# A change to a kernel

A Trainium2 kernel in raw Bass. Each change is traced through the code before it is run; then its result is given, and at the end why.

## The inputs

From the reference program:

~~~python
D_MODEL = 1024
BATCH = 1
SEQ = 128
DEPTH = 2
DEC_BATCH = 1
DEC_SEQ = 1024
PAST_LEN = 128
GRID_W = 64
N_MIXERS = 2
N_DIFF_LAYERS = (DEPTH + 1) // 2
N_GQA_LAYERS = DEPTH // 2
DIFF_HEADS = 8
DIFF_HEAD_DIM = 64
DIFF_WIDTH = DIFF_HEADS * 2 * DIFF_HEAD_DIM
GQA_HEADS = 16
GQA_KV_HEADS = 4
GQA_GROUP = GQA_HEADS // GQA_KV_HEADS
GQA_HEAD_DIM = 64
GQA_Q_WIDTH = GQA_HEADS * GQA_HEAD_DIM
GQA_KV_WIDTH = GQA_KV_HEADS * GQA_HEAD_DIM
ROPE_DIM = 64
ROPE_THETA = 10000.0
D_FF = 2816
CONV_WIDTH = 3
Q_BLOCK = 128
NORM_EPS = 1e-6
N_MOD = 6
kernel_name = "hybrid_diffattn_gqa_convffn_dit_step"
_drawn_inputs = setup_inputs
def setup_inputs(seed: int = 0) -> dict:
    key = jax.random.key(seed)
    ks = jax.random.split(key, 25)
    nrm = lambda k, shape: jax.random.normal(k, shape, jnp.float32)
    dh2 = 2 * DIFF_HEAD_DIM
    return {
        "x_prompt": nrm(ks[0], (BATCH, SEQ, D_MODEL)),
        "x_sample": nrm(ks[1], (DEC_BATCH, DEC_SEQ, D_MODEL)),
        "cache_k_diff": nrm(ks[2], (DEC_BATCH, N_DIFF_LAYERS, DIFF_HEADS, PAST_LEN, dh2)),
        "cache_v_diff": nrm(ks[3], (DEC_BATCH, N_DIFF_LAYERS, DIFF_HEADS, PAST_LEN, dh2)),
        "cache_k_gqa": nrm(ks[4], (DEC_BATCH, N_GQA_LAYERS, GQA_KV_HEADS, PAST_LEN, GQA_HEAD_DIM)),
        "cache_v_gqa": nrm(ks[5], (DEC_BATCH, N_GQA_LAYERS, GQA_KV_HEADS, PAST_LEN, GQA_HEAD_DIM)),
        "c": nrm(ks[6], (DEC_BATCH, D_MODEL)),
        "c_ctx": nrm(ks[7], (D_MODEL,)),
        "mod_w": nrm(ks[8], (DEPTH, D_MODEL, N_MOD * D_MODEL)) * D_MODEL ** -0.5,
        "mod_b": nrm(ks[9], (DEPTH, N_MOD * D_MODEL)) * 0.02,
        "norm_attn": 1.0 + 0.05 * nrm(ks[10], (DEPTH, D_MODEL)),
        "norm_ffn": 1.0 + 0.05 * nrm(ks[11], (DEPTH, D_MODEL)),
        "w_qkv_diff": nrm(ks[12], (N_DIFF_LAYERS, D_MODEL, 3 * DIFF_WIDTH)) * D_MODEL ** -0.5,
        "w_o_diff": nrm(ks[13], (N_DIFF_LAYERS, DIFF_WIDTH, D_MODEL)) * DIFF_WIDTH ** -0.5,
        "lambda_diff": 0.1 * nrm(ks[14], (N_DIFF_LAYERS, 4, DIFF_HEAD_DIM)),
        "subln_diff": 1.0 + 0.05 * nrm(ks[15], (N_DIFF_LAYERS, dh2)),
        "w_qkv_gqa": nrm(ks[16], (N_GQA_LAYERS, D_MODEL, GQA_Q_WIDTH + 2 * GQA_KV_WIDTH)) * D_MODEL ** -0.5,
        "w_o_gqa": nrm(ks[17], (N_GQA_LAYERS, GQA_Q_WIDTH, D_MODEL)) * GQA_Q_WIDTH ** -0.5,
        "q_norm_gqa": 1.0 + 0.05 * nrm(ks[18], (N_GQA_LAYERS, GQA_HEAD_DIM)),
        "k_norm_gqa": 1.0 + 0.05 * nrm(ks[19], (N_GQA_LAYERS, GQA_HEAD_DIM)),
        "w_up": nrm(ks[20], (DEPTH, D_MODEL, 2 * D_FF)) * D_MODEL ** -0.5,
        "conv_w": nrm(ks[21], (DEPTH, CONV_WIDTH, 2 * D_FF)) * CONV_WIDTH ** -0.5,
        "conv_b": nrm(ks[22], (DEPTH, 2 * D_FF)) * 0.02,
        "w_down": nrm(ks[23], (DEPTH, D_FF, D_MODEL)) * D_FF ** -0.5,
        "final_norm": 1.0 + 0.05 * nrm(ks[24], (D_MODEL,)),
    }
def setup_inputs(seed=0):
    import zlib
    import numpy as np
    out = dict(_drawn_inputs(seed))
    spreads = {}
    factors = {'cache_k_gqa': 5.487, 'cache_v_gqa': 5.064, 'q_norm_gqa': 8.0, 'conv_b': 3.801}
    for name, (base, spread) in spreads.items():
        noise = np.random.default_rng([zlib.crc32(name.encode()), seed]).standard_normal(out[name].shape)
        drawn = base * np.exp(spread * noise) if base else spread * noise
        out[name] = __import__('jax').numpy.asarray(drawn.astype(out[name].dtype))
    for name, factor in factors.items():
        out[name] = (out[name] * factor).astype(out[name].dtype)
    return out
~~~

## The kernel

This version passes the check below. Parts that the changes do not touch are left out, as marked.

~~~python
from collections import namedtuple
from contextlib import ExitStack
import numpy as np
import concourse.bass as bass
from concourse import mybir
F32 = mybir.dt.float32
F32R = mybir.dt.float32r
ALU = mybir.AluOpType
ACT = mybir.ActivationFunctionType
AX = mybir.AxisListType
P = 128
D = 1024
# ... lines 13 to 22 left out
HEADS = 8
# ... lines 24 to 26 left out
QT = NS // P
# ... lines 28 to 45 left out
class Ring:
# ... lines 47 to 49 left out
        self.before, self.per_head, self.head = before, per_head, head
        self.index = 0 if head is None else head
    def bank(self, name):
        return WORK + (self.before + self.names[name]) % 2
    def earlier(self, name):
        return self.index * (self.per_head // 2) + (self.before + self.names[name]) // 2
    def done(self, name):
        return self.index * self.per_head + self.before + self.names[name] + 1
# ... lines 58 to 61 left out
    def wait_read(self, eng, free, name):
        eng.wait_ge(*self.read(free, name))
    def read(self, free, name):
        return free[self.bank(name)], self.earlier(name) + 1
# ... lines 66 to 83 left out
def build(nc, a):
# ... lines 85 to 87 left out
    with ctx:
        sb = lambda n, s, d=F32: ctx.enter_context(nc.sbuf_tensor(n, s, d))
        g.PS = ctx.enter_context(nc.psum_tensor("psum", [P, 8, 512], F32))
        g.ident = sb("ident", [P, P])
# ... lines 92 to 95 left out
        g.par = sb("par", [P, 5 * P])
        g.mod = sb("mod", [P, 2 * NMOD, 2])
        g.sc = sb("sc", [P, KC, 32])
        g.coef = sb("coef", [P, 4, KC, 2])
# ... lines 100 to 105 stand in the diff
        g.wl = sb("wl", [P, 2, KC, P], F32R)
        g.one = sb("one", [P, 1])
        g.oh_save = nc.dram_tensor("oh_save", [HEADS, P, T], F32, kind="Internal").ap()
        g.ol_save = nc.dram_tensor("ol_save", [HEADS, P, T], F32, kind="Internal").ap()
# ... lines 110 to 124 left out
def scope(g, name, sbufs, sems, shared=None, reused=False):
    s = ExitStack()
    held = {n: s.enter_context(g.nc.sbuf_tensor(f"{name}_{n}", shape, dt)) for n, (shape, dt) in sbufs.items()}
    for n in sems.split():
        if reused:
            held[n] = g.nc.alloc_semaphore(name=f"{name}_{n}")
        elif shared is None:
# ... lines 132 to 136 left out
    if reused:
# ... lines 138 to 146 left out
        last = product(pe, g.PS[:, bank, 0:NB], wh[:, k, :], wl[:, k, :], g.Hh[:, k, n * NB:(n + 1) * NB],
                       g.Hl[:, k, n * NB:(n + 1) * NB], k == 0, k == KC - 1)
# ... lines 149 to 162 left out
def first_out_weights_hi(g, act, b, layer, m):
    act.wait_ge((b.wo_in0, b.wo_in1)[m], 16 * OUT_DMAS[layer])
    act.activation(g.wh[:, m, :, :], g.wr[:, m, :, :], ACT.Copy).then_inc(b.wo_hi, 1)
def first_out_weights_lo(g, pool, b, m):
    pool.wait_ge(b.wo_hi, m + 1)
    pool.tensor_tensor(g.wl[:, m, :, :], g.wr[:, m, :, :], g.wh[:, m, :, :].bitcast(F32), ALU.subtract).then_inc(b.wo_lo, 1)
OUT_LOADS = 16 * 2 * (HEADS - 1)
def load_outputs(g, sp, b):
    for k in range(HEADS - 1):
        sp.dma_start(g.Hh[:, k, :].bitcast(F32), g.oh_save[k]).then_inc(b.o_in, 16)
        sp.dma_start(g.Hl[:, k, :].bitcast(F32), g.ol_save[k]).then_inc(b.o_in, 16)
def store_output(g, pool, b, h, p, last, y, start):
    t0, n = PAIRS[p]
    pieces = 2 * (len(PAIRS) * h + p)
    cols = slice(t0 * P, (t0 + n) * P)
    y = y[:, 0:n * P]
    if last:
        hi, lo = g.Hh[:, HEADS - 1, cols], g.Hl[:, HEADS - 1, cols]
    else:
        hi, lo = b.yh[:, 0:n * P], b.yl[:, 0:n * P]
        pool.wait_ge(b.y_out, 16 * pieces + 16)
    pool.tensor_tensor(hi, y, g.one[:, :].to_broadcast([P, n * P]), ALU.mult).then_inc(b.y_split, 1)
    pool.wait_ge(b.y_split, pieces + start + 1)
    pool.tensor_tensor(lo, y, hi.bitcast(F32), ALU.subtract).then_inc(b.y_split, 1)
    if not last:
        pool.wait_ge(b.y_split, pieces + start + 2)
        for save, part in ((g.oh_save, hi), (g.ol_save, lo)):
            pool.dma_start(save[bass.ds(h, 1), :, cols].rearrange("o p t -> (o p) t"), part.bitcast(F32)).then_inc(b.y_out, 16)
# ... lines 191 to 203 left out
class Norm:
    def __init__(self, g, b, index, which, order, stat_banks, full=None):
        self.g, self.b, self.index, self.which, self.order = g, b, index, which, order
# ... lines 207 to 213 left out
        self.full = full
# ... lines 215 to 230 left out
        done = sums_before(self.order, e)
# ... lines 232 to 245 left out
    def root(self, pool, n):
        pool.wait_ge(self.b.ms_d, self.n0 + n + 1)
        pool.tensor_tensor(self.b.r[:, n, :], self.b.ms[:, n, :], self.g.half[:, 0:3], ALU.pow).then_inc(self.b.r_d, 1)
    def spread(self, pe, n):
        pe.wait_ge(self.b.r_d, self.n0 + n + 1)
        for i in range(3):
            last = pe.matmul(self.g.PS[:, self.banks[n], i * P:(i + 1) * P], self.b.r[:, n, i:i + 1].to_broadcast([P, P]),
                             self.g.ident[:, :], start=True, stop=True)
        last.then_inc(self.b.bc, 1)
# ... lines 255 to 291 left out
        last = dve.tensor_tensor(
            g.mod[:, 16 * s:16 * s + 16, cond].rearrange("p (j k) -> p j k", j=4),
            src.rearrange("p (k j c) -> p c j k", k=4, j=4)[:, cond],
            g.par[:, PC_MB + 16 * s:PC_MB + 16 * s + 16].rearrange("p (j k) -> p j k", j=4), ALU.add)
# ... lines 296 to 301 left out
        last = dve.scalar_tensor_tensor(g.coef[:, i, :, cond], g.mod[:, sc:sc + KC, cond], 1.0, g.par[:, w:w + KC], ALU.add, ALU.mult)
    return last
def phase_input(g):
    nc, a, PS = g.nc, g.a, g.PS
# ... lines 306 to 317 left out
    with stack, nc.Block() as block:
        @block.sync
        def _(sp):
# ... lines 321 to 339 left out
            sp.dma_start(b.lrow[:, :, :].rearrange("p a d -> p (a d)"),
                         a.lambda_diff.rearrange("l a d -> (l a d)").partition_broadcast(P)).then_inc(b.lam_in, 16)
# ... lines 342 to 377 left out
        def _(pool):
            pool.memset(b.rows[:, :, :], 0.0).then_inc(b.zeroed, 1)
            pool.memset(g.ident[:, :], 0.0).then_inc(b.const, 1)
# ... lines 381 to 451 left out
        def _(dve):
# ... lines 453 to 466 left out
            def guard(n):
                dve.wait_ge(b.x_sq, 3 * n + 3)
                dve.tensor_scalar(b.ms[:, n, :], b.ss[:, 3 * n:3 * n + 3], 1.0 / D, EPS, ALU.mult, ALU.add).then_inc(b.ms_d, 1)
# ... lines 470 to 488 left out
def phase_trunk(g, layer):
    nc, PS = g.nc, g.PS
# ... lines 491 to 510 left out
    with stack, nc.Block() as block:
# ... lines 512 to 758 left out
        def _(dve):
            def conv(i, j, step):
# ... lines 761 to 765 left out
                if step == 0:
                    dve.wait_ge(b.up_out, 4 * i + j + 1)
                    dve.tensor_scalar(c, u[:, 0:PADT], tap(0), bias, ALU.mult, ALU.add).then_inc(b.conv, 1)
                else:
                    dve.wait_ge(b.conv, n + step)
                    dve.scalar_tensor_tensor(c, u[:, step:step + PADT], tap(step), c, ALU.mult, ALU.add).then_inc(b.conv, 1)
            def mult(i, j):
                dve.wait_ge(b.conv, 3 * (4 * i + j) + 3)
                dve.wait_ge(b.silu, 2 * i + j // 2 + 1)
                dve.tensor_tensor(b.c[:, j, :], b.c[:, j - 1, :], b.c[:, j, :], ALU.mult).then_inc(b.prod, 1)
# ... lines 776 to 849 left out
def phase_final(g):
    nc, a, PS = g.nc, g.a, g.PS
# ... lines 852 to 854 left out
    y_out = [b.y_out0, b.y_out1]
    with stack, nc.Block() as block:
        @block.tensor
        def _(pe):
            for t in range(TT):
                if t >= 4:
                    pe.wait_ge(b.y_d, t - 3)
# ... lines 862 to 868 left out
        def _(act):
            act.dma_start(b.w[:, :], a.final_norm.partition_broadcast(P)).then_inc(b.w_in, 16)
# ... lines 871 to 876 left out
        def _(pool):
            for t in range(TT):
                pool.wait_ge(b.ms_d, t + 1)
                pool.tensor_tensor(b.r[:, t:t + 1], b.ms[:, t:t + 1], g.half[:, 0:1], ALU.pow).then_inc(b.r_d, 1)
        @block.vector
        def _(dve):
            dve.wait_ge(b.w_in, 16)
            def mean(t):
                dve.wait_ge(b.sq_d, t + 1)
                dve.tensor_scalar(b.ms[:, t:t + 1], b.ss[:, t:t + 1], 1.0 / D, EPS, ALU.mult, ALU.add).then_inc(b.ms_d, 1)
            mean(0)
            for t in range(TT):
                if t + 1 < TT:
                    mean(t + 1)
                dve.wait_ge(b.r_d, t + 1)
                if t >= 2:
                    dve.wait_ge(y_out[t % 2], 16 * (t // 2))
                dve.scalar_tensor_tensor(two(b.y[:, t % 2, :]), tile(t), b.r[:, t:t + 1], two(b.w[:, :]), ALU.mult,
                                         ALU.mult).then_inc(b.y_d, 1)
        @block.sync
        def _(sp):
            for t in range(TT):
                sp.wait_ge(b.y_d, t + 1)
                dst = a.y_sample[0, t * P:(t + 1) * P, :] if t < QT else a.y_prompt[0, :, :]
                sp.dma_start(dst, b.y[:, t % 2, :]).then_inc(y_out[t % 2], 16)
# ... lines 902 to 909 left out
def rotate_step(step, link, dve, x, lo_part, hi_part, off, width, cos, sin, rot=None):
# ... lines 911 to 914 left out
    elif step == 1:
        link(dve.tensor_tensor(rot, rot, sin[:, :], ALU.mult))
    elif step == 2:
        link(dve.tensor_tensor(x[:, s], x[:, s], rot, ALU.add))
    elif step == 3:
# ... lines 920 to 929 left out
TILES = QT + 1
STEPS = TILES + 1
def groups_of(t):
    return [(0, 3), (3, 3), (6, 3)] if t < QT else [(0, 1)]
PAIRS = [(0, 2), (2, 2), (4, 2), (6, 2), (8, 1)]
def transposes(g, pe, bank, row, c0, n):
    for c in range(n):
        last = pe.transpose(g.PS[:, bank, c * P:(c + 1) * P], row[:, (c0 + c) * P:(c0 + c + 1) * P], g.ident[:, :])
# ... lines 938 to 940 left out
def phase_diff_attention(g):
    nc, a, PS = g.nc, g.a, g.PS
    w = chunks(a.w_qkv_diff[0])
    b, stack = scope(g, "da", {
# ... lines 945 to 947 left out
        "rot": ([P, NS], F32), "mw": ([P, 2, 512], F32), "acc": ([P, 512], F32),
        "v": ([P, KW // P, P], F32), "e0": ([P, 2, NKEY], F32), "e1": ([P, NKEY], F32),
        "pt": ([P, TT, 2 * P], F32), "o": ([P, 2, 2 * P], F32), "sq": ([P, 2, 2 * P], F32), "y": ([P, 2, 2 * P], F32),
        "yh": ([P, 2 * P], F32R), "yl": ([P, 2 * P], F32R), "ck": ([P, P], F32),
# ... lines 952 to 963 stand in the diff
    def step_uses(h, s):
        ahead, ahead2 = h + 1 < HEADS, h + 2 < HEADS
        if s == 0:
# ... lines 967 to 973 stand in the diff
        u += [("PV", p) for p in PV_AT.get(s, [])]
# ... lines 975 to 981 stand in the diff
    USES = [[u for s in range(STEPS) for u in step_uses(h, s)] for h in range(HEADS)]
    BEFORE = [len(FIRST) + sum(len(u) for u in USES[:h]) for h in range(HEADS)]
    DONE_BEFORE_LAST = BEFORE[HEADS - 1]
    UNIT = {"k": 0, "q": 1, "v": 2}
    COL = {"q": 0, "k": HEADS, "v": 2 * HEADS}
    Head = namedtuple("Head", "index odd")
# ... lines 988 to 996 left out
    def after(h, n):
        return Head(h.index + n, (h.odd + n) % 2)
    HEAD0 = Head(0, 0)
# ... lines 1000 to 1003 left out
    with stack, nc.Block() as block:
        @block.sync
        def _(sp):
# ... lines 1007 to 1013 left out
            def cached_keys(h):
                if h.index:
                    sp.wait_ge(b.ko_out, 16 * h.index)
                sp.dma_start(b.ck[:, :], one(a.cache_k_diff, h)).then_inc(b.ck_in, 16)
            def new_keys(h, ring):
                ring.wait_read(sp, free, ("ko",))
                sp.dma_start(one(a.new_k_diff, h), b.ck[:, :]).then_inc(b.ko_out, 16)
            def swap_keys(h, ring):
                if h.index:
                    sp.wait_ge(b.rope, 2 * ROPE_STEPS * h.index)
                    ring.wait_read(sp, free, ("W", "k", 1))
                else:
                    sp.wait_ge(b.ahead, len(AHEAD))
                ring.wait_read(sp, free, ("W", "k", 2))
                rope_swap(sp, b.rot[:, :], b.k[:, PAST:NKEY], b.kswap)
            def swap_queries(h, ring):
                sp.wait_ge(b.rope, 2 * ROPE_STEPS * h.index + 3)
                if h.index:
# ... lines 1032 to 1037 stand in the diff
                sp.dma_start(b.cos[:, :], a.rope_cos).then_inc(b.tab, 16)
                swap_keys(HEAD0, ring)
                load_w(after(HEAD0, 1), "k")
                new_keys(HEAD0, ring)
                swap_queries(HEAD0, ring)
                load_w(after(HEAD0, 1), "q")
            def body(h, ring, ahead, ahead2):
                if not ahead:
                    sp.wait_ge(b.w_lo, 3 * HEADS - 2)
                    sp.wait_ge(b.full, DONE_BEFORE_LAST)
                    first_out_weights(g, sp, b, 0)
                if h.index:
                    sp.wait_ge(b.full, BEFORE[h.index - 1] + USES[h.index - 1].index(("PV", 4)) + 1)
                sp.wait_ge(b.v_out, 16 * h.index + 16)
                sp.dma_start(b.v[:, 0, :], one(a.cache_v_diff, h)).then_inc(b.cv_in, 16)
                ring.wait_read(sp, free, ("vt", 2))
                sp.dma_start(one(a.new_v_diff, h), b.v[:, KW // P - 1, :]).then_inc(b.v_out, 16)
# ... lines 1055 to 1070 stand in the diff
            sp.wait_ge(b.v_out, 16 * HEADS + 16)
        @block.scalar
        def _(act):
            def w_hi(h, x):
                act.wait_ge(b.w_in, 16 * (unit(h, x) - 1))
                act.activation(g.wh[:, slot(h, x), :, :], g.wr[:, 0, :, :], ACT.Copy).then_inc(b.w_hi, 1)
            def copy_out(ring, use, dst, cols, parts=1, scale=1.0):
                act.wait_ge(b.full, ring.done(use))
                src = PS[:, ring.bank(use), 0:cols]
                act.activation(dst, src.rearrange("p (n t) -> p n t", n=parts) if parts > 1 else src, ACT.Copy, scale=scale)\
                    .then_inc(free[ring.bank(use)], 1)
            def project(ring, use, x, n):
                dst, off = {"k": (b.k, PAST), "q": (b.q, 0), "v": (b.vt, 0)}[x]
                dst, scale = dst[:, off + n * NB:off + (n + 1) * NB], SCALE if x == "q" else 1.0
                if ring is None:
                    act.activation(dst, PS[:, AHEAD[use], 0:NB], ACT.Copy, scale=scale).then_inc(b.ahead, 1)
                else:
                    copy_out(ring, use, dst, NB, scale=scale)
            def softmax(h, t):
                for m in range(2):
                    e = b.e0[:, t % 2, :] if m == 0 else b.e1[:, :]
                    act.wait_ge(b.nmax, 2 * (TILES * h.index + t) + m + 1)
                    act.activation(like_banks(e, t), banks(g, m, t), ACT.Exp, bias=b.nb[:, m:m + 1],
# ... lines 1094 to 1101 stand in the diff
            def others(ring, h, use):
                if use[0] == "PV":
                    outputs(ring, h, use[1])
                if use[0] == "W":
                    project(ring, use, *use[1:])
                if use[0] == "W+":
                    if h is None:
# ... lines 1109 to 1112 left out
                if use[0] == "ko":
                    if h is not None:
                        act.wait_ge(b.ko_out, 16 * h.index + 16)
                    copy_out(ring, use, b.ck[:, :], P)
            def next_slice(ring, h, s):
                if ("M", s - 1) in step_uses(h.index, s) and (h.index, s) != (SLICES - 1, STEPS - 2):
                    act.wait_ge(b.full, ring.done(("M", s - 1)))
                    load_slice(act, h.index + (s == STEPS - 2), s % KC)
            def first(ring):
# ... lines 1122 to 1124 left out
                for use in FIRST:
                    others(ring, None, use)
                    if use == ("W", "k", 2):
                        w_hi(HEAD0, "v")
                    if use == ("W", "q", 2):
                        w_hi(after(HEAD0, 1), "k")
                softmax(HEAD0, 0)
            def body(h, ring, ahead, ahead2):
                for s in range(STEPS):
                    uses = [u for u in step_uses(h.index, s) if u[0] not in ("M", "MT")]
                    first_w = [u for u in uses[:1] if u[0] == "W"]
                    if first_w and 0 < s < TILES:
                        next_slice(ring, h, s)
                        softmax(h, s)
                    for use in uses:
                        if use in first_w:
                            others(ring, h, use)
                        if use[0] == "vt":
                            if use[1] == 0:
                                act.wait_ge(b.v_out, 16 * h.index + 16)
# ... lines 1145 to 1149 left out
                    if not first_w and 0 < s < TILES:
                        next_slice(ring, h, s)
                        softmax(h, s)
                    for use in uses:
                        if use not in first_w and use[0] != "W+":
                            others(ring, h, use)
                    if ahead and s in (1, 4):
                        w_hi(after(h, 1), W_HI_AT[s])
                    if ahead2 and s == 7:
                        w_hi(after(h, 2), "k")
                    if not ahead and s in (2, 3):
# ... lines 1161 to 1163 left out
                if ahead:
                    softmax(after(h, 1), 0)
                if ahead2:
                    others(ring, h, ("W+",))
            heads(act, first, body)
        @block.gpsimd
        def _(pool):
            def w_lo(h, x):
                pool.wait_ge(b.w_hi, unit(h, x) - 1)
                pool.tensor_tensor(g.wl[:, slot(h, x), :, :], g.wr[:, 0, :, :], g.wh[:, slot(h, x), :, :].bitcast(F32),
                                   ALU.subtract).then_inc(b.w_lo, 1)
            def root(ring, p):
# ... lines 1176 to 1184 stand in the diff
                    pool.memset(b.y[:, 0, i:i + 1], 0.0).then_inc(b.y_split, 1)
                pool.dma_start(b.sin[:, :], a.rope_sin).then_inc(b.y_out, 16)
                w_lo(HEAD0, "v")
                w_lo(after(HEAD0, 1), "k")
            def body(h, ring, ahead, ahead2):
# ... lines 1190 to 1206 stand in the diff
            def project(ring, use, h, x, n):
                if n == 0:
                    pe.wait_ge(b.w_lo, unit(h, x) - 1)
                ring.wait_free(pe, free, use)
                linear_bank(g, pe, ring.bank(use), g.wh[:, slot(h, x)], g.wl[:, slot(h, x)], n).then_inc(b.full, 1)
            def do(ring, h, use):
                what, bank = use[0], ring.bank(use)
                if what == "W":
                    return project(ring, use, after(h, 1) if ring.head is not None else h, *use[1:])
                if what == "W+":
                    return project(ring, use, after(h, 2 if ring.head is not None else 1), "k", 0)
                if what == "M":
# ... lines 1219 to 1221 left out
                    for j in range(4):
                        last = pe.matmul(PS[32 * j:32 * j + 32, bank, :], g.sc[:, k, :], mw[j], start=True, stop=True)
                    last.then_inc(b.full, 1)
                    return
                if what == "MT":
                    ring.wait_read(pe, free, ("M", KC - 1))
                    ring.wait_free(pe, free, use)
                    for k in range(4):
                        last = pe.transpose(PS[:, bank, k * P:(k + 1) * P], b.acc[:, k * P:(k + 1) * P], g.ident[:, :])
# ... lines 1231 to 1233 left out
                out = PS[:, bank, :]
                if what == "vt":
                    for c in range(3):
                        t = 3 * use[1] + c
                        last = pe.transpose(out[:, c * P:(c + 1) * P], b.vt[:, t * P:(t + 1) * P], g.ident[:, :])
                elif what == "ck":
                    pe.wait_ge(b.ck_in, 16 * (h.index + 1) + 16 if ring.head is not None else 16)
                    last = pe.transpose(out[:, 0:P], b.ck[:, :], g.ident[:, :])
                elif what == "ko":
                    ring.wait_read(pe, free, ("W", "k", 2))
                    last = pe.transpose(out[:, 0:P], b.k[:, NKEY:KW], g.ident[:, :])
                elif what == "T":
                    t, (c0, n) = use[1], groups_of(use[1])[use[2]]
                    if use[2] == 0:
                        pe.wait_ge(b.prob, TILES * h.index + t + 1)
                    last = transposes(g, pe, bank, b.e0[:, t % 2, :], c0, n)
                elif what == "PV":
                    t0, n = PAIRS[use[1]]
                    if use[1] == 0:
                        pe.wait_ge(b.cv_in, 16 * h.index + 16)
                    evacuated = [("T", t, i) for t in range(t0, t0 + n) for i in range(len(groups_of(t)))]
                    evacuated = [u for u in evacuated if ring.bank(u) != bank]
# ... lines 1256 to 1259 left out
                        last = pe.matmul(out[:, 0:n * P], b.v[:, value_chunk(t0, c), :], b.pt[:, c, 0:n * P],
                                         start=c == 0, stop=c == nk - 1)
                elif what == "ST":
                    p = use[1]
# ... lines 1264 to 1275 stand in the diff
                if t == 0:
                    pe.wait_ge(b.rope, 2 * ROPE_STEPS * h.index + 2 * ROPE_STEPS)
                if h.index or t:
                    pe.wait_ge(b.exp, 2 * (TILES * h.index + t))
                for n, key, width in spans:
                    for x, (q, k) in enumerate(((b.nqh, b.nkh), (b.nql, b.nkh), (b.nqh, b.nkl))):
                        for m in range(2):
                            r = slice(m * DH, (m + 1) * DH)
                            done = pe.matmul(PS[:, 3 * m + n, 0:width], q[r, h.odd, t * P:(t + 1) * P], k[r, h.odd, key:key + width],
# ... lines 1285 to 1287 left out
            def first(ring):
                for use in FIRST:
                    do(ring, HEAD0, use)
                pe.wait_ge(b.ahead, len(AHEAD))
                scores_by_rows(HEAD0, 0)
            def body(h, ring, ahead, ahead2):
                for s in range(STEPS):
# ... lines 1295 to 1298 left out
                    if 0 < s < TILES:
                        scores_by_rows(h, s)
                    for use in uses:
                        if use[0] == "M":
                            continue
                        if ahead and use == ("PV", 4):
                            scores_by_rows(after(h, 1), 0)
# ... lines 1306 to 1308 left out
        def _(dve):
            def rope(h, x, steps):
                n = 2 * ROPE_STEPS * h.index + (ROPE_STEPS if x == "q" else 0) + steps[0]
                link = Chain(dve, b.rope, n)
                for step in steps:
                    if x == "k":
                        if step == 0:
                            dve.wait_ge(b.kswap, SWAP * h.index + SWAP)
                        rotate_step(step, link, dve, b.k, b.nkl[:, h.odd, :], b.nkh[:, h.odd, :], PAST, KW, b.cos, b.sin, b.rot[:, :])
                    else:
                        if step == 0:
                            dve.wait_ge(b.qswap, SWAP * h.index + SWAP)
                        rotate_step(step, link, dve, b.q, b.nql[:, h.odd, :], b.nqh[:, h.odd, :], 0, T, b.cos, b.sin, b.rot[:, :])
            dve.wait_ge(b.tab, 16)
            dve.wait_ge(b.y_out, 16)
            dve.tensor_scalar(b.wsub[:, :], g.par[:, PC_SUB:PC_SUB + 1], 1.0 - LAMBDA_INIT, None, ALU.mult).then_inc(b.sub, 1)
            dve.wait_ge(b.sub, 1)
            def maxima(h, t):
                for m in range(2):
                    dve.wait_ge(b.s_mm, 2 * (TILES * h.index + t) + m + 1)
                    dve.reduce_max(b.nb[:, m:m + 1], banks(g, m, t), AX.XY if t < QT else AX.X, negate=True).then_inc(b.nmax, 1)
            def combine(h, t):
                link = Chain(dve, b.soft, 3 * (TILES * h.index + t))
                e0, e1 = b.e0[:, t % 2, 0:keys(t)], b.e1[:, 0:keys(t)]
                dve.wait_ge(b.exp, 2 * (TILES * h.index + t) + 2)
                link(dve.reciprocal(b.rl[:, :], b.l[:, 1:2]))
                link(dve.scalar_tensor_tensor(b.c2[:, :], b.l[:, 0:1], b.rl[:, :], g.lam[:, 0:1], ALU.mult, ALU.mult))
                dve.scalar_tensor_tensor(e0, e1, b.c2[:, :], e0, ALU.mult, ALU.add).then_inc(b.prob, 1)
                link(dve.scalar_tensor_tensor(b.el[:, t:t + 1], b.l[:, 0:1], EPS, b.l[:, 0:1], ALU.mult, ALU.mult))
            def mean_square(ring, p):
                (t0, n), use = PAIRS[p], ("ST", p)
                dve.wait_ge(b.full, ring.done(use))
# ... lines 1341 to 1351 stand in the diff
                src = PS[:, ring.bank(use), :]
                if k == 0:
                    done = dve.tensor_copy(b.acc[:, :], src)
                else:
                    ring.wait_read(dve, free, ("M", k - 1))
                    done = dve.tensor_tensor(b.acc[:, :], b.acc[:, :], src, ALU.add)
                done.then_inc(free[ring.bank(use)], 1)
            def first(ring):
                ring.wait_read(dve, free, ("ck",))
                ring.wait_read(dve, free, ("ko",))
                rope(HEAD0, "k", range(ROPE_STEPS))
                rope(HEAD0, "q", range(ROPE_STEPS))
# ... lines 1364 to 1371 stand in the diff
                        maxima(h, s)
                    if ahead and s in K_ROPE:
                        if s == min(K_ROPE):
                            ring.wait_read(dve, free, ("ck",))
                            ring.wait_read(dve, free, ("ko",))
                        rope(after(h, 1), "k", K_ROPE[s])
                    if ahead and s in Q_ROPE:
                        rope(after(h, 1), "q", Q_ROPE[s])
                    combine(h, s)
                    for p in ST_AT.get(s, []):
                        mean_square(ring, p)
# ... lines 1383 to 1397 stand in the diff
    for m in range(2):
        last = pe.matmul(out[m * DH:(m + 1) * DH, :], r[:, m:m + 1].to_broadcast([P, DH]), g.ident[:, :], start=True, stop=True)
    return last
def load_gqa_weights(g, eng, x, slot, sem):
# ... lines 1402 to 1410 left out
def gqa_filler(j, s):
    if s in PAIR_AT:
        return [("PV", j, PAIR_AT[s])]
# ... lines 1414 to 1418 left out
def gqa_previous(j, s):
    return gqa_filler(j, s - 1) if s else (gqa_filler(j - 1, STEPS - 1) if j else [])
# ... lines 1421 to 1424 left out
def gqa_in_front(j, s):
    uses = gqa_transposes(j, s)
    if s == STEPS - 1:
# ... lines 1428 to 1437 left out
class Places:
    def __init__(self, uses):
        self.index, self.prior, self.place, count = {}, {}, {}, {}
        for i, (use, place) in enumerate(uses):
# ... lines 1442 to 1444 left out
    def done(self, use):
        return self.index[use] + 1
# ... lines 1447 to 1449 left out
    def wait_read(self, eng, free, use):
        eng.wait_ge(free[self.place[use]], self.prior[use] + 1)
    def number(self, use):
        return {"F": WORK, "C": WORK + 1}.get(self.place[use], self.place[use])
    def bank(self, g, use):
        return g.PS[:, self.number(use), :]
    def rows(self, g, use, n):
        return g.PS[:, self.number(use), 0:n * P].rearrange("p (c q) -> p c q", c=n)
def phase_gqa_attention(g):
    nc, a, PS = g.nc, g.a, g.PS
# ... lines 1460 to 1468 left out
    free = {"F": b.free0, "C": b.free1, 0: b.free2, 1: b.free3, 2: b.free4}
# ... lines 1470 to 1484 left out
    ring = Places([(u, "FC"[i % 2]) for i, u in enumerate(FIRST)]
                  + [(u, gqa_place(u)) for j in range(HEADS) for s in range(STEPS) for u in gqa_transposes(j, s) + gqa_filler(j, s)])
# ... lines 1487 to 1495 left out
    with stack, nc.Block() as block:
        @block.sync
        def _(sp):
# ... lines 1499 to 1508 left out
            def swap_queries(j):
                if j == 0:
                    sp.wait_ge(b.ahead, len(AHEAD))
# ... lines 1512 to 1527 left out
            for p in range(2):
                for m in range(2):
                    sp.dma_start(ck[:, p, m * DH:(m + 1) * DH], a.cache_k_gqa[0, 0, 2 * p + m]).then_inc(b.ck_in, 16)
            sp.dma_start(b.cos[:, :], a.rope_cos).then_inc(b.tab, 16)
            swap_keys(0)
            for p in range(2):
                for m in range(2):
                    sp.dma_start(b.v[:, p, 0, m * DH:(m + 1) * DH], a.cache_v_gqa[0, 0, 2 * p + m]).then_inc(b.cv_in, 16)
# ... lines 1536 to 1552 left out
            sp.wait_ge(b.y_out, 32 * len(PAIRS) * (HEADS - 1) + 16)
            load_outputs(g, sp, b)
            sp.wait_ge(b.o_in, OUT_LOADS)
# ... lines 1556 to 1558 left out
        def _(act):
# ... lines 1560 to 1599 left out
            def softmax(j, t):
                for m in range(2):
# ... lines 1602 to 1605 left out
                    act.wait_ge(b.nmax, 2 * (TILES * j + t) + m + 1)
                    act.activation(like_banks(b.e[:, m, :], t), banks(g, m, t), ACT.Exp, bias=b.nb[:, m:m + 1],
                                   scale=b.r[:, j % 2, t, m:m + 1], accum_out=b.l[:, t % 4, m:m + 1]).then_inc(b.exp, 1)
            def filler_out(use):
                if use[0] == "Q":
                    queries_out(*use[1:])
                if use[0] == "PV":
# ... lines 1613 to 1615 left out
                    if done:
                        act.wait_ge(b.y_d, done)
# ... lines 1618 to 1670 left out
        def _(pool):
# ... lines 1672 to 1676 left out
            def root(x):
# ... lines 1678 to 1682 left out
                pool.tensor_tensor(r.rearrange("p a b -> p (a b)"), b.ms[:, :, :].rearrange("p a b -> p (a b)"),
                                   g.half[:, 0:1].to_broadcast([P, 2 * TT]), ALU.pow).then_inc(b.r_d, 1)
            def store(j, p):
                done = len(PAIRS) * j + p
                pool.wait_ge(b.y_d, done + 1)
                store_output(g, pool, b, j, p, j == HEADS - 1, b.y[:, done % 2, :], 0)
            pool.dma_start(b.sin[:, :], a.rope_sin).then_inc(b.y_out, 16)
# ... lines 1690 to 1708 left out
            pool.wait_ge(b.y_split, 2 * len(PAIRS) * HEADS)
        @block.tensor
        def _(pe):
# ... lines 1712 to 1722 left out
            def key_roots(p):
                pe.wait_ge(b.r_d, MEAN["K", p])
# ... lines 1725 to 1729 left out
            def prompt_keys(p):
                pe.wait_ge(b.normed, 3 * p + 3)
                pe.wait_ge(*((b.ck_d, 2), (b.ko_d, 1))[p])
                pe.transpose(PS[:, 4, (2 + p) * P:(3 + p) * P], k[p][:, NKEY:KW], g.ident[:, :]).then_inc(b.side, 1)
# ... lines 1734 to 1741 left out
            def scores(j, t):
# ... lines 1743 to 1748 left out
                if j or t:
                    pe.wait_ge(b.exp, 2 * (TILES * j + t))
# ... lines 1751 to 1760 left out
            def tile_transposes(use):
                _, j, t, m, i = use
                if i == 0:
                    pe.wait_ge(b.exp, 2 * (TILES * j + t) + m + 1)
# ... lines 1765 to 1770 left out
            def weighted_values(j, p):
# ... lines 1772 to 1774 left out
                pe.wait_ge(b.rl_d, len(PAIRS) * j + p + 1)
                for i in range(n):
                    broadcast_heads(g, pe, out[:, BC0 + i * P:BC0 + (i + 1) * P], b.rl[:, i, :])
                if p == 0 and j % 4 == 0:
                    pe.wait_ge(b.cv_in, 16 * 4)
# ... lines 1780 to 1790 left out
            pe.wait_ge(b.ahead, 3)
            pe.wait_ge(b.ck_in, 16 * 4)
# ... lines 1793 to 1795 left out
            pe.wait_ge(b.ahead, len(AHEAD))
# ... lines 1797 to 1822 left out
            for j in range(HEADS):
                for s in range(STEPS):
# ... lines 1825 to 1833 left out
                    for use in gqa_filler(j, s):
                        if use[0] == "Q":
                            project(use[:2], use[2])
                        elif use[0] == "QS":
                            ring.wait_free(pe, free, use)
                            mean_squares(ring.bank(g, use)[:, 0:2 * TT], b.sq, 3 * NN + NN * use[1]).then_inc(b.full, 1)
# ... lines 1840 to 1842 left out
        def _(dve):
            def guard(x, src):
                c = MEAN[x]
                if c > 1:
                    dve.wait_ge(b.r_d, c - 1)
# ... lines 1848 to 1861 left out
            def normal_keys(p):
                dve.wait_ge(b.side, SIDE[f"KB{p}"])
                for n in range(NN):
                    s = slice(PAST + n * NB, PAST + (n + 1) * NB)
                    dve.scalar_tensor_tensor(k[p][:, s], k[p][:, s], g.par[:, PC_KN:PC_KN + 1], PS[:, 1 + n, 0:NB], ALU.mult,
                                             ALU.mult).then_inc(b.normed, 1)
            def maxima(j, t):
                for m in range(2):
# ... lines 1870 to 1872 left out
                    if t == 0 and m == 0:
                        dve.wait_ge(b.r_d, MEAN["Q", j])
                    dve.wait_ge(b.mx, c)
                    dve.tensor_tensor(b.nb[:, m:m + 1], b.nm[:, m:m + 1], b.r[:, j % 2, t, m:m + 1], ALU.mult).then_inc(b.nmax, 1)
            def sums(j, p):
                t0, n = PAIRS[p]
                dve.wait_ge(b.exp, 2 * (TILES * j + t0 + n))
                dve.reciprocal(b.rl[:, 0:n, :], b.l[:, t0 % 4:t0 % 4 + n, :]).then_inc(b.rl_d, 1)
            def divide(j, p):
                n, done = PAIRS[p][1] * P, len(PAIRS) * j + p
                ring.wait_read(dve, free, ("PV", j, p))
                if done >= 2:
                    dve.wait_ge(b.y_split, 2 * (done - 1))
                dve.tensor_tensor(b.y[:, done % 2, 0:n], b.yb[:, 0, 0:n], b.yb[:, 1, 0:n], ALU.mult).then_inc(b.y_d, 1)
            dve.tensor_scalar(b.wq[:, :], g.par[:, PC_QN:PC_QN + 1], SCALE, None, ALU.mult).then_inc(b.wq_d, 1)
            dve.wait_ge(b.tab, 16)
            dve.wait_ge(b.y_out, 16)
# ... lines 1890 to 1900 left out
            for j in range(HEADS):
                for s in range(STEPS):
# ... lines 1903 to 1910 left out
                    for use in gqa_previous(j, s):
                        if use[0] == "QS":
                            dve.wait_ge(b.full, ring.done(use))
                            guard(("Q", use[1]), ring.bank(g, use)[:, 0:2 * TT]).then_inc(free[ring.place[use]], 1)
# ... lines 1915 to 1945 left out
~~~

## The check

Each version is built for the chip and then run in the instruction-level simulator with its race detector on. The run must end, and the outputs must be finite and agree with the reference within bounds. A version can fail by a data race, a semaphore race, a deadlock, NaN or inf, wrong values, a read of memory that it has not written, or a refusal by the build. The simulator fills memory that was never written with NaN and refuses most reads of bytes that still belong to an earlier tile.

## Change 1, to the kernel above

~~~diff
--- before.py
+++ after.py
@@ -100,6 +100,7 @@
         g.lam = sb("lam", [P, 4])
         g.Hh = sb("Hh", [P, KC, T], F32R)
         g.Hl = sb("Hl", [P, KC, T], F32R)
+        g.r_rows = nc.dram_tensor("r_rows", [2, 2, P], F32, kind="Internal").ap()
         g.x_save = nc.dram_tensor("x_save", [P, KC, T], F32, kind="Internal").ap()
         g.wr = sb("wr", [P, 2, KC, P])
         g.wh = sb("wh", [P, 2, KC, P], F32R)
@@ -952,12 +953,12 @@
         "nb": ([P, 2], F32), "l": ([P, 2], F32), "rl": ([P, 1], F32), "c2": ([P, 1], F32), "el": ([P, TT], F32),
         "ms": ([P, 5, 2], F32), "r": ([P, 5, 2], F32), "wsub": ([P, 1], F32)},
         "tab w_in w_hi w_lo free0 free1 ahead mw_in coef full s_mm nmax exp prob rope kswap qswap"
-        " ck_in cv_in ko_out v_out r_d y_out sub soft y_split wo_in0 wo_in1 wo_hi wo_lo o_in", reused=True)
+        " ck_in cv_in ko_out v_out r_d r_out r_in y_d y_out sub soft y_split wo_in0 wo_in1 wo_hi wo_lo o_in", reused=True)
     free = {WORK: b.free0, WORK + 1: b.free1}
     SLICES = 5
     mw = [b.mw[:, 0, :], b.mw[:, 1, :]] + [g.wr[:, 1, 4 * j:4 * j + 4, :].rearrange("p k n -> p (k n)") for j in range(2)]
     PROJ = [None, ("k", 1), ("k", 2), ("q", 0), ("q", 1), ("q", 2), ("v", 0), ("v", 1), ("v", 2)]
-    PV_AT, ST_AT, BC_AT = {2: [0], 4: [1], 6: [2], 8: [3], 9: [4]}, {3: [0], 5: [1], 7: [2], 9: [3, 4]}, {4: [0], 6: [1], 8: [2], 9: [3, 4]}
+    PV_AT, ST_AT, Y_AT = {2: [0], 4: [1], 6: [2], 8: [3], 9: [4]}, {3: [0], 5: [1], 7: [2], 9: [3, 4]}, {5: [0], 7: [1], 9: [2]}
     K_ROPE, Q_ROPE = {4: (0, 1), 5: (2, 3), 6: (4,)}, {7: (0, 1, 2), 8: (3, 4)}
     W_HI_AT = {1: "q", 4: "v", 7: "k"}
     Y0 = 3
@@ -967,7 +968,7 @@
             return [("vt", i) for i in range(3)]
         tiles = [("T", s - 1, i) for i in range(len(groups_of(s - 1)))]
         if s == STEPS - 1:
-            last = tiles + [("PV", 4), ("ST", 3), ("ST", 4)] + [("W+",)] * ahead2 + [("BC", 3), ("BC", 4)]
+            last = tiles + [("PV", 4), ("ST", 3), ("ST", 4)] + [("W+",)] * ahead2
             return [("MT",)] * (h < SLICES) + last
         proj = [("W",) + PROJ[s]] if ahead else []
         u = proj + tiles if s == STEPS - 2 else tiles + proj
@@ -975,7 +976,6 @@
         u += [("ST", p) for p in ST_AT.get(s, [])]
         if ahead and s in (2, 3):
             u += [("ck",) if s == 2 else ("ko",)]
-        u += [("BC", p) for p in BC_AT.get(s, [])]
         return [("M", s - 1)] * (h < SLICES) + u
     AHEAD = {("W", "k", 0): 0, ("W", "q", 0): 2, ("W", "k", 1): 1, ("W", "q", 1): 3}
     FIRST = [("W", "k", 2), ("ck",), ("ko",), ("W", "q", 2), ("W", "v", 0), ("W", "v", 1), ("W", "v", 2), ("W+",)]
@@ -1032,6 +1032,25 @@
                     ring.wait_read(sp, free, ("W", "q", 1))
                 ring.wait_read(sp, free, ("W", "q", 2))
                 rope_swap(sp, b.rot[:, :], b.q[:, 0:NS], b.qswap)
+            def spread_out(h, p):
+                n, done = PAIRS[p][1], len(PAIRS) * h.index + p
+                sp.wait_ge(b.r_d, done + 1)
+                if done >= 2:
+                    sp.wait_ge(b.r_in, 16 * (done - 1))
+                sp.dma_start(g.r_rows[done % 2, 0:n].rearrange("i q -> q i"), b.r[:, p, 0:n],
+                             allow_slow_non_contiguous=True).then_inc(b.r_out, 16)
+            def spread_in(h, p):
+                n, done = PAIRS[p][1], len(PAIRS) * h.index + p
+                sp.wait_ge(b.r_out, 16 * done + 16)
+                sp.wait_ge(b.y_split, max(2 * (done - 1), 0) + Y0)
+                sp.dma_start(b.y[:, done % 2, 0:n * P],
+                             g.r_rows[done % 2, 0:n].rearrange("i q -> (i q)").partition_broadcast(P)).then_inc(b.r_in, 16)
+            def spread(h, p):
+                spread_out(h, p)
+                spread_in(h, p)
+            def spread_end(h):
+                spread(h, 3)
+                spread(h, 4)
             def first(ring):
                 load_w(HEAD0, "v")
                 cached_keys(HEAD0)
@@ -1055,16 +1074,23 @@
                 if not ahead:
                     sp.wait_ge(b.y_out, 32 * len(PAIRS) * (HEADS - 1) + 16)
                     load_outputs(g, sp, b)
+                    for p in range(3):
+                        spread(h, p)
+                    spread_end(h)
                     return
                 load_w(after(h, 1), "v")
                 cached_keys(after(h, 1))
                 swap_keys(after(h, 1), ring)
+                spread(h, 0)
                 if ahead2:
                     load_w(after(h, 2), "k")
                 new_keys(after(h, 1), ring)
+                spread(h, 1)
                 swap_queries(after(h, 1), ring)
+                spread(h, 2)
                 if ahead2:
                     load_w(after(h, 2), "q")
+                spread_end(h)
             heads(sp, first, body)
             sp.wait_ge(b.o_in, OUT_LOADS)
             sp.wait_ge(b.ko_out, 16 * HEADS)
@@ -1094,8 +1120,8 @@
                                    accum_out=b.l[:, m:m + 1]).then_inc(b.exp, 1)
             def outputs(ring, h, p):
                 n = PAIRS[p][1] * P
-                if p >= 2:
-                    ring.wait_read(act, free, ("BC", p - 2))
+                if h.index or p >= 2:
+                    act.wait_ge(b.y_d, len(PAIRS) * h.index + p - (1 if p else 0))
                 act.wait_ge(b.full, ring.done(("PV", p)))
                 act.activation(b.sq[:, p % 2, 0:n], PS[:, ring.bank(("PV", p)), 0:n], ACT.Square)
                 copy_out(ring, ("PV", p), b.o[:, p % 2, 0:n], n)
@@ -1176,9 +1202,9 @@
                 n = PAIRS[p][1]
                 ring.wait_read(pool, free, ("ST", p))
                 pool.tensor_tensor(b.r[:, p, 0:n], b.ms[:, p, 0:n], g.half[:, 0:n], ALU.pow).then_inc(b.r_d, 1)
-            def store(ring, h, p, last):
-                ring.wait_read(pool, free, ("BC", p))
-                store_output(g, pool, b, h.index, p, last, b.y[:, (h.odd + p) % 2, :], Y0)
+            def store(h, p):
+                pool.wait_ge(b.y_d, len(PAIRS) * h.index + p + 1)
+                store_output(g, pool, b, h.index, p, h.index == HEADS - 1, b.y[:, (h.odd + p) % 2, :], Y0)
             def first(ring):
                 pool.memset(b.v[:, KW // P - 1, :], 0.0).then_inc(b.v_out, 16)
                 for i in range(Y0):
@@ -1190,17 +1216,20 @@
                 for s in range(STEPS):
                     for p in ST_AT.get(s, []):
                         root(ring, p)
-                    for p in BC_AT.get(s - 1, []):
-                        store(ring, h, p, not ahead)
+                    for p in Y_AT.get(s, []):
+                        store(h, p)
+                    if s == 1 and h.index:
+                        for p in (3, 4):
+                            store(after(h, -1), p)
                     if ahead and s in (1, 4):
                         w_lo(after(h, 1), W_HI_AT[s])
                     if ahead2 and s == 7:
                         w_lo(after(h, 2), "k")
                     if not ahead and s in (2, 3):
                         first_out_weights_lo(g, pool, b, s - 2)
-                for p in BC_AT[STEPS - 1]:
-                    store(ring, h, p, not ahead)
             heads(pool, first, body)
+            for p in (3, 4):
+                store(after(HEAD0, HEADS - 1), p)
             pool.wait_ge(b.y_split, 2 * len(PAIRS) * HEADS + Y0)
         @block.tensor
         def _(pe):
@@ -1264,12 +1293,6 @@
                     ring.wait_read(pe, free, ("PV", p))
                     for i in range(PAIRS[p][1]):
                         last = pe.matmul(out[:, i:i + 1], b.sq[:, p % 2, i * P:(i + 1) * P], g.ones_v[:, :], start=True, stop=True)
-                elif what == "BC":
-                    p = use[1]
-                    pe.wait_ge(b.r_d, len(PAIRS) * h.index + p + 1)
-                    for i in range(PAIRS[p][1]):
-                        last = pe.matmul(out[:, i * P:(i + 1) * P], b.r[:, p, i:i + 1].to_broadcast([P, P]), g.ident[:, :],
-                                         start=True, stop=True)
                 last.then_inc(b.full, 1)
             def scores_by_rows(h, t):
                 spans = [(n, n * NB, NB) for n in range(NN)] if t < QT else [(0, NKEY, P)]
@@ -1341,11 +1364,12 @@
                 dve.tensor_tensor(b.ms[:, p, 0:n], b.el[:, t0:t0 + n], PS[:, ring.bank(use), 0:n], ALU.add)\
                     .then_inc(free[ring.bank(use)], 1)
             def normalise(ring, h, p):
-                n, use = PAIRS[p][1] * P, ("BC", p)
-                dve.wait_ge(b.full, ring.done(use))
-                dve.wait_ge(b.y_split, 2 * (len(PAIRS) * h.index + p) + Y0 - 2)
-                dve.scalar_tensor_tensor(b.y[:, (h.odd + p) % 2, 0:n], b.o[:, p % 2, 0:n], b.wsub[:, :], PS[:, ring.bank(use), 0:n],
-                                         ALU.mult, ALU.mult).then_inc(free[ring.bank(use)], 1)
+                n, done = PAIRS[p][1] * P, len(PAIRS) * h.index + p
+                if ring is not None:
+                    ring.wait_read(dve, free, ("PV", p))
+                dve.wait_ge(b.r_in, 16 * done + 16)
+                y = b.y[:, done % 2, 0:n]
+                dve.scalar_tensor_tensor(y, b.o[:, p % 2, 0:n], b.wsub[:, :], y, ALU.mult, ALU.mult).then_inc(b.y_d, 1)
             def accumulate(ring, h, k):
                 use = ("M", k)
                 dve.wait_ge(b.full, ring.done(use))
@@ -1364,8 +1388,11 @@
                 maxima(HEAD0, 0)
             def body(h, ring, ahead, ahead2):
                 for s in range(TILES):
-                    for p in BC_AT.get(s - 1, []):
+                    for p in Y_AT.get(s, []):
                         normalise(ring, h, p)
+                    if s == 1 and h.index:
+                        for p in (3, 4):
+                            normalise(None, after(h, -1), p)
                     if ("M", s - 1) in step_uses(h.index, s):
                         accumulate(ring, h, s - 1)
                     if s:
@@ -1383,15 +1410,15 @@
                 if h.index < SLICES:
                     dve.wait_ge(b.full, ring.done(("MT",)))
                     add_mod_bias(g, dve, h.index + 1, PS[:, ring.bank(("MT",)), :]).then_inc(free[ring.bank(("MT",))], 1)
-                for p in BC_AT[TILES - 1]:
+                for p in Y_AT[TILES]:
                     normalise(ring, h, p)
                 for p in ST_AT[TILES]:
                     mean_square(ring, p)
                 if ahead:
                     maxima(after(h, 1), 0)
-                for p in BC_AT[TILES]:
-                    normalise(ring, h, p)
             heads(dve, first, body)
+            for p in (3, 4):
+                normalise(None, after(HEAD0, HEADS - 1), p)
             for i in range(1, 4):
                 coefficients(g, dve, i)
 def broadcast_heads(g, pe, out, r):
~~~

### Trace

1. Hunks in order.
   - `g.r_rows`: new DRAM tensor [2,2,128] F32.
   - Semaphores `r_out`, `r_in`, `y_d` are added. `BC_AT` becomes `Y_AT = {5:[0],7:[1],9:[2]}`.
   - `("BC", p)` leaves the ring, five uses per head.
   - SP gains `spread_out` (b.r to r_rows), `spread_in` (r_rows broadcast into b.y), `spread` and `spread_end`, called in `body`.
   - ACT `outputs` waits on `y_d` in place of a BC read.
   - Pool `store` waits on `y_d`; pairs 3 and 4 move to step 1 of the next head, or after the last head.
   - PE loses the BC matmuls with their `r_d` wait.
   - DVE `normalise` reads b.y from SBUF instead of PSUM and increments `y_d`; pairs 3 and 4 move likewise.

2. Does the ring's parity break when five uses go? A middle head with `h < SLICES` has 3 vt, 25 T, 5 PV, 5 ST, 8 W, 1 W+, 2 ck/ko, 8 M and 1 MT: 58 uses. Before, it had 63, an odd number, and later heads had 54. Counts vary by head, and `BEFORE` is summed from `USES`, so `bank = WORK + (before + i) % 2` follows. The ring's construction is left out. From `BEFORE` alone, dropping BC is consistent on every engine, because all take names from the same lists.

3. Are the slot indices consistent? `done % 2` with done = 5h+p equals (h+p) % 2, which is `(h.odd + p) % 2` in `store`. `after(h,-1)` from odd 0 gives (−1) % 2 = 1. `after(HEAD0,7)` gives odd 1. They agree.

4. Legality and first writes. `g.r_rows[done % 2, 0:n].rearrange("i q -> q i")` is [128,n], matching `b.r[:, p, 0:n]`; the strided side is DRAM, flagged `allow_slow_non_contiguous`. The read back, n*128 elements broadcast to 128 partitions, fits `b.y[:, done % 2, 0:n*P]`. r_rows is read only after `wait_ge(b.r_out, 16*done+16)`, so it is written first. DVE takes two SBUF tensors at partition 0, a legal form.

5. WAR on b.o. ACT waits y_d >= 5h for p=0 and p=1, so the previous head's pairs 3 and 4 are consumed. For p=2 it is 5h+1, for p=3 5h+2, for p=4 5h+3. Slot p%2 was last read by pair p−2, whose count is 5h+p−1: right each time. `sq` is covered too, since y_d follows r_in, r_out, r_d and the ST matmul.

6. WAR on b.y and r_rows. `spread_in` waits y_split >= 2*(done−1)+3, meaning stores through done−2 are finished: the former user of that slot. `spread_out` waits r_in >= 16*(done−1), meaning reads of rows through done−2 are finished: again the slot's former user. For done=2: 16 and pair 0. These are the proper counts.

7. WAR on b.r and b.ms. `root(h+1,p)` follows `mean_square(h+1,p)` on DVE, which comes after DVE's wait on r_in for (h,p); that implies r_out. This closes.

8. Can SP deadlock? In a middle head, `swap_keys` needs W k 2 (step 2), then spread 0 needs root 0 (step 3), before DVE's step 5 normalise. `new_keys` needs ko (step 3). Spread 1 needs root 1 at step 5, which Pool issues ahead of `store(h,0)`. `swap_queries` needs rope +3 (step 5) and q 2 (step 5), and qswap is wanted at step 7. Spread 2 needs root 2 at step 7. `spread_end` needs roots 3 and 4 at step 9. ACT's PV 4 wants y_d 5h+3, which DVE gives in its tail before `mean_square` 3, after MT, the first PE use of step 9. No cycle shows.

9. Last head: SP waits y_out >= 32*5*7+16, so head 6's stores 3 and 4 must finish. Pool does them at step 1 of head 7, fed by `spread_end(6)`, already issued. Then pairs 0 to 4 follow. DVE and Pool finish 3 and 4 after `heads`. It ends.

10. Is each `r_in` wait met only by the intended increments? All `spread_in` DMAs add 16 to the single `r_in`. DVE waits `16*done+16`. This is safe only if `spread_in(done+1)` cannot start until `spread_in(done)` is known complete. In SP itself, `spread_out(done+1)` waits r_in >= 16*done, which covers indices through done−1 only; `spread_in(done+1)` adds r_out and a y_split wait for stores through done−1. Neither covers `spread_in(done)`.

11. Does r_d order it instead? For p=0 then 1: DVE's `normalise` 0 (step 5) waits r_in before `mean_square` 1 at step 5, so root 1, r_d and spread 1 come after. For 1 then 2: `normalise` 1 at step 7 precedes `mean_square` 2. For 2 then 3: the tail runs `normalise` 2 before `mean_square` 3. For 4 then the next 0: `normalise` 4 at step 1 precedes step 3. All four are ordered.

12. For 3 then 4: DVE's tail runs `mean_square` 3 and `mean_square` 4 back to back, with `normalise(None, ..., 3)` only at step 1 of the next head. Head 0: `spread_in(3)` is issued after r_out 64. `spread_out(4)` waits r_d >= 5 (Pool root 4, no r_in dependency on index 3) and r_in >= 48 (indices 0 to 2). `spread_in(4)` waits r_out >= 80 and y_split >= 9 (stores 0 to 2). None needs r_in 64. So `spread_in(3)` and `spread_in(4)` can be in flight together on one semaphore, while DVE waits for 64.

13. What does that permit? The Trainium skill's DMA page states that two DMAs in flight sharing a semaphore can let a wait pass before the first has fully landed, since the later one's engine completions fill the count; it also states completion is not FIFO per issuing engine. So the wait at 64 can be met by increments of DMA 4, with y slot 1 partly old. The intervening r_out round trip for pair 4 makes it unlikely in time but orders nothing. The kernel's final phase splits `y_out0`/`y_out1` for overlapping DMAs; `r_in` has no split.

14. Weighing: slots, counts, ring and progress close. The one open place is `r_in` at pairs 3 and 4 of every head, a structural ambiguity present on every build. The forecast is a semaphore race report, ahead of any wrong value.

Verdict before the run: it fails with a semaphore race (chance of passing: 20 in 100).

### Result

The version passed the check. It also gave the right result on a Trainium2 chip.

## Why change 1 passed

A near version read memory that it had not written, or went out of bounds:

~~~text
RuntimeError: Attempt to read data for sbuf tensor da_r (id: 64) accessed memory that's partially uninitialized
~~~

From that version to this one:

~~~diff
--- before.py
+++ after.py
@@ -1038,5 +1038,5 @@
                 if done >= 2:
                     sp.wait_ge(b.r_in, 16 * (done - 1))
-                sp.dma_start(g.r_rows[done % 2].rearrange("i q -> q i"), b.r[:, p, :],
+                sp.dma_start(g.r_rows[done % 2, 0:n].rearrange("i q -> q i"), b.r[:, p, 0:n],
                              allow_slow_non_contiguous=True).then_inc(b.r_out, 16)
             def spread_in(h, p):
@@ -1050,8 +1050,6 @@
                 spread_in(h, p)
             def spread_end(h):
-                spread_out(h, 3)
-                spread_out(h, 4)
-                spread_in(h, 3)
-                spread_in(h, 4)
+                spread(h, 3)
+                spread(h, 4)
             def first(ring):
                 load_w(HEAD0, "v")
@@ -1075,8 +1073,8 @@
                 sp.dma_start(one(a.new_v_diff, h), b.v[:, KW // P - 1, :]).then_inc(b.v_out, 16)
                 if not ahead:
+                    sp.wait_ge(b.y_out, 32 * len(PAIRS) * (HEADS - 1) + 16)
+                    load_outputs(g, sp, b)
                     for p in range(3):
                         spread(h, p)
-                    sp.wait_ge(b.y_out, 32 * len(PAIRS) * (HEADS - 1) + 16)
-                    load_outputs(g, sp, b)
                     spread_end(h)
                     return
~~~

The place nearest to breaking is pairs 3 and 4, whose broadcasts into `b.y` count on one semaphore, `r_in`. No direct wait puts `spread_in` 4 behind `spread_in` 3. What orders them is `spread(h, 3)` followed by `spread(h, 4)`. The row store of pair 4 is issued on the same SP queue after broadcast 3, and `spread_in` 4 waits `r_out` for 80 in head 0.

By the Trainium skill's DMA page, a DMA's semaphore write lands only after every earlier write from that SDMA engine. Both DMAs have 128 as slowest dimension, so likely k = 16 and the same 16 engines. A full `r_out` of 80 then implies that broadcast 3 has landed and counted before broadcast 4 starts. Whether the simulator reasons this way is not run.

The near version failed elsewhere. It stored `b.r[:, p, :]`, while `root` writes only `b.r[:, p, 0:n]`; pair 4 has n = 1, so column 1 of that row has no writer. That fits the message's "partially uninitialized" `da_r`; likely pair 4, since the message names no pair. `0:n` keeps the read to written columns. It had two other differences: both stores and then both broadcasts in `spread_end`, which put no store between the broadcasts, and, in the last head, the spreads of pairs 0 to 2 ahead of the `y_out` wait and `load_outputs`. The effect of either alone is not run.

The trace in hindsight. Steps 10, 12 and 13 went wrong. Step 10 names the `r_out` wait of `spread_in(done+1)` and still says "Neither covers `spread_in(done)`". Step 12 lists `r_out >= 80` among the waits of `spread_in(4)`, then concludes from "None needs r_in 64" that the two broadcasts "can be in flight together"; step 13 says the round trip "orders nothing". Only `r_in` waits, direct or through a chain of other engines, were counted. The same DMA page, under HWDGE ordering, makes each semaphore increment follow all earlier writes of its engine. Its caution about completion not being FIFO concerns a later DMA on fewer engines, such as k = 1 after k = 16. The printed shapes, `rearrange("i q -> q i")` and `partition_broadcast(P)`, both lead with 128, which pointed to k = 16 for each.

Step 14 carried this claim into the forecast. The claimed second use of `r_in` is therefore not a fault in the passing version.

Step 4 compared the shape of `b.r[:, p, 0:n]` but did not ask who writes it. `root` and `mean_square` both use `0:n`, which closes that place and is what the near version got wrong. The slot, wait-count and progress steps hold on recount. In step 2, "later heads had 54" is true of head 5 alone: head 6 has no `W+` and had 53, and head 7 also has no `W`, `ck` or `ko` and had 43. Its conclusion stands, since `BEFORE` is summed from `USES`.

To carry over. When two DMAs on one HWDGE queue share a semaphore, check whether the later one waits for the full count of a DMA issued between them that uses the same engines. When a DMA reads a tile filled by ragged groups, check that it reads only the columns the short group writes.
